# A change to a kernel

A Trainium2 kernel in raw Bass. Each change is traced through the code before it is run; then its result is given, and at the end why.

## The inputs

From the reference program:

~~~python
D_MODEL = 1024
BATCH = 1
SEQ = 512
DEPTH = 2
HEAD_DIM = 64
ROPE_DIMS = HEAD_DIM // 4
ROPE_THETA = 500000.0
Q_BLOCK = 128
CONV_W = 3
CONV_WIDTH = 512
DIFF_HEADS = 4
DIFF_V_DIM = 2 * HEAD_DIM
NSA_HEADS = 8
NSA_GROUPS = 2
NSA_HPG = NSA_HEADS // NSA_GROUPS
CMP_BLOCK = 32
CMP_STRIDE = 16
SEL_BLOCK = 64
SEL_TOPK = 16
N_LOCAL_SEL = 2
WINDOW = 512
PHI_HIDDEN = 128
BRANCH_WIDTH = 512
N_BRANCHES = 3
D_FF = 2816
ALPHA = (2 * DEPTH) ** 0.25
BETA = (8 * DEPTH) ** -0.25
LN_EPS = 1e-5
NEG = -1e30
BIG = 1e30
COL_SIZES = (CONV_WIDTH, CONV_WIDTH, CONV_WIDTH,
             DIFF_HEADS * 2 * HEAD_DIM, DIFF_HEADS * 2 * HEAD_DIM, DIFF_HEADS * DIFF_V_DIM,
             NSA_HEADS * HEAD_DIM, 6 * NSA_GROUPS * HEAD_DIM, N_BRANCHES * NSA_HEADS,
             N_BRANCHES * D_MODEL)
D_IN = sum(COL_SIZES)
SPLIT_POINTS = tuple(int(c) for c in np.cumsum(COL_SIZES)[:-1])
N_MIXERS = 2
N_A_LAYERS = (DEPTH + 1) // 2
N_B_LAYERS = DEPTH // 2
RMS_EPS = 1e-6
def setup_inputs(seed=0):
    out = dict(first_inputs(seed))
    for name, value in second_inputs(seed + 1).items():
        if name != "x":
            out[name + "_2"] = value
    return out
def setup_inputs(seed=0):
    import zlib
    import numpy as np
    out = dict(_drawn_inputs(seed))
    spreads = {}
    factors = {'diff_lambda': 2.957,
     'diff_subln': 6.569,
     'ffn_conv_b': 3.234,
     'a_gate_b_2': 8.0,
     'b_w1_2': 8.0,
     'b_w2_2': 8.0,
     'b_a0_2': 3.055,
     'b_a1_2': 3.023,
     'b_a2_2': 3.154,
     'b_gn_b_2': 8.0,
     'nsa_cmp_pos': 4.416,
     'a_conv_b_2': 3.256,
     'a_b_out_2': 3.48}
    for name, (base, spread) in spreads.items():
        noise = np.random.default_rng([zlib.crc32(name.encode()), seed]).standard_normal(out[name].shape)
        drawn = base * np.exp(spread * noise) if base else spread * noise
        out[name] = __import__('jax').numpy.asarray(drawn.astype(out[name].dtype))
    for name, factor in factors.items():
        out[name] = (out[name] * factor).astype(out[name].dtype)
    return out
~~~

## The kernel

This version passes the check below. Parts that the changes do not touch are left out, as marked.

~~~python
import concourse.bass as bass
from concourse import mybir
from concourse.alu_op_type import AluOpType as ALU
from contextlib import ExitStack
import math
import numpy as np
F32 = mybir.dt.float32
F32R = mybir.dt.float32r
ACT = mybir.ActivationFunctionType
AXX = mybir.AxisListType.X
P = 128
S = 512
# ... lines 13 to 16 left out
HD = 64
# ... lines 18 to 29 left out
RING = 4
CHUNK = 8 * P
# ... lines 32 to 65 left out
S2 = 256
MH, MT = 4, 2
MEM_TURNED = (6, 6, 6, 0)
K1_BANKS = (4, 6, 7, 5)
F2T = 4 * KT
RMS_EPS, GN_EPS = 1e-6, 64e-5
LRU_C = 8.0
K0 = math.exp(-0.5)
RC = S // P
QU = 4
# ... lines 76 to 81 stand in the diff
C_MQ, C_MK, C_MV, C_MO = 8, 8, 8, 8
HALF = F2T // 2
C_HUP, C_HDN = HALF, 2 * KT
B_MV1 = C_MV // 2 + C_MQ
B_MO = C_MV + C_MQ
B_MFF = B_MO + C_MO
C_TAIL = B_MFF + 2 * (C_HUP + C_HDN)
B_LRU = DEPTH * CPL
B_K0 = B_LRU + C_LRU_IN + C_LRU_GATE
B_LRU_OUT = B_K0 + C_MK
# ... lines 92 to 96 left out
B_R = B_V + KT
B_RWO = B_R + KT
B_TAIL1 = B_RWO + C_RWO
N_CHUNKS = B_TAIL1 + C_TAIL
SPLIT_RUNS = ((B_LRU, C_LRU_IN), (B_LRU_OUT, C_LRU_OUT + C_TAIL), (B_RWO, C_RWO + C_TAIL))
SPL = CPL - C_PHI
def n_split(c):
    if c < CPL:
        return c if c <= B_PHI else c - C_PHI
    return DEPTH * SPL + sum(min(max(c - b, 0), n) for b, n in SPLIT_RUNS)
# ... lines 107 to 119 left out
for _name, _n in (("mask1", 2 * CH), ("mask2", 2 * CH), ("upper", SUB), ("lower", SUB), ("reset", S), ("ones", P), ("sel", NHR + 30)):
# ... lines 121 to 151 left out
def build(nc, a, out, stop=None):
    ctx = ExitStack()
    with ctx:
# ... lines 155 to 166 left out
        def over(name, first, n, dt=F32):
            return nc.alloc_sbuf_tensor_at(name, [P, n, S], dt, offset=arena_base + first * S * 4)[:]
        ring, RL = both("ring", [P, RING, CHUNK])
        RHF, RH = both("rounded", [P, RING, CHUNK])
        X, XL = over("X", 0, KT), over("X_lo", 0, KT, F32R)
        AH = over("source_hi", 8, KT, F32R)
        XH, XHF = AH, AH.bitcast(F32)
        Z = over("Z", 16, 28)
        PROB, PT = Z[:, 0:8, :], Z[:, 8:12, :]
        Y, YL = over("Y", 44, 12), over("Y_lo", 44, 12, F32R)
        SCR = Y[:, 4:12, :]
        PAIR = [over(f"PAIR{b}", 56 + 4 * b, RING) for b in range(2)]
        YB = over("YB", 56, ST).rearrange("p t (h d) -> p t h d", h=DH)
        YC = over("YC", 60, HPG)
        DV = over("DV", 64, ST)
        def tiles(*parts):
            return [t[:, i, :] for t in parts for i in range(t.shape[1])]
        SWAP = over("SWAP", 68, 2)
# ... lines 185 to 187 left out
        YH = tiles(over("Y_hi_a", 28, 4, F32R), over("Y_hi", 16, 8, F32R))
        YLs = tiles(over("Y_lo_a", 44, 4, F32R), over("Y_lo_b", 24, 4, F32R), over("Y_lo_c", 36, 4, F32R))
        RS = sb("RS", [P, S])
        G0 = tiles(over("G0_a", 68, 5), over("G0_b", 53, 3))
        GATES = G0 + tiles(over("G1_a", 64, 4), over("G1_b", 32, 4), over("G2_a", 48, 4), over("G2_b", 40, 2), over("G2_c", 52, 1)) + [RS[:]]
        M, ML = G0, tiles(over("M_lo_a", 68, 5, F32R), over("M_lo_b", 53, 3, F32R))
        MR = tiles(over("M_hi", 56, KT, F32R))
        T1 = over("T1", 60, KT)
        FH, FL, FHR = over("F", 16, FT), over("F_lo", 16, FT, F32R), over("F_hi", 16 + FT, FT, F32R)
        FHRF = FHR.bitcast(F32)
        T = over("T", 8, KT)
        N, NL = over("N", 56, KT), over("N_lo", 56, KT, F32R)
        ZL2 = over("Z_lo", 16, 28, F32R)
        HW, HL = over("H", 16, HALF), over("H_lo", 16, HALF, F32R)
        HR = over("H_hi", 16 + HALF, HALF, F32R)
        HRF = HR.bitcast(F32)
        PART = over("PART", 48, KT)
        MEMT, CST2T, RELU = over("MEM", 64, 4), over("CST2", 68, 4), over("RELU", 68, 4)
        MEM_HI, MEM_LO = over("MEM_hi", 40, 4, F32R), over("MEM_lo", 52, 4, F32R)
# ... lines 207 to 209 left out
        SOLVE_TMP = nc.alloc_sbuf_tensor_at("SOLVE_TMP", [P, 2 * P], F32, offset=const_base)
        GSIG = sb("GSIG", [P, ST, 3, NH])
        CST = sb("CST", [P, NCST])
# ... lines 213 to 216 left out
        CS = sb("CS", [P, ST, NH, NCMP])
# ... lines 218 to 261 left out
        w_hi, w_lo = sem("w_hi"), sem("w_lo")
# ... lines 263 to 285 left out
        MK = Z[:, 8:12, :].rearrange("p k s -> p (k s)").rearrange("p (k s) -> p k s", k=KT)
        MV = Z[:, 12:16, :].rearrange("p k s -> p (k s)").rearrange("p (k n) -> p k n", k=2)
# ... lines 288 to 290 left out
        SPARE = RHF[:].rearrange("p j (e s) -> p (j e) s", e=2)
        VSGF = VSG[:].rearrange("p t n -> p (t n)")
        CSF = CS[:].rearrange("p t h n -> p (t h n)")
        cos0 = CCOL["cos"][0]
        MIX = [[T[:, n, :] for n in range(KT)], [SPARE[:, n, :] for n in range(KT)]]
        TW, TA_, TG = Y[0:HD, 8, :], Y[HD:P, 8, :], Y[:, 10, :]
        AR = over("AR", 8, 2 * KT).rearrange("p (a n) s -> p a n s", a=2)
        BH, KH, VH = Y[:, 0:KT, :], Z[:, 8:16, :], Z[:, 16:24, :]
        G2W = CST[:, cos0:cos0 + D]
        LEF = LE[:].rearrange("p a b c t -> p (a b c t)")
        STAGE = Y[:, 11, :].rearrange("p (i c h t) -> p i c h t", i=2, c=RC, h=2)
        SOLVE = Z[:, 24:28, :].rearrange("p k s -> p (k s)").rearrange("p (i s t) -> p i s t", i=2, s=SUB)
# ... lines 303 to 324 stand in the diff
            return PAR2[:, c + i:c + (m if n is None else i + n)]
        def cst2(name, i=0, n=None):
            c, m = C2COL[name]
            return CST2[:, c + i:c + (m if n is None else i + n)]
        par2_in = sem("par2_in")
        cst2_in = sem("cst2_in")
        mem_in = sem("mem_in")
        xr2 = sem("xr2")
        t_ready = sem("t_ready")
        rms_sq, rms_var, rms_std, rms_inv, rms_fac = [sem(f"rms_{k}") for k in ("sq", "var", "std", "inv", "fac")]
# ... lines 335 to 342 left out
        SQX = Z[:, 0:KT, :]
        MSQ = Y[:, 0:4, :].rearrange("p t n -> p (t n)").rearrange("p (k s) -> p k s", k=KT)
        MSUM = Y[:, 4, 0:S2]
        MEM_FACTOR, MEM_FACTOR_T = SOLVE_TMP[:, 0:S2], MS[:, 0, 0:2]
        KEYS1 = Z[:, 24:28, :].rearrange("p k s -> p (k s)").rearrange("p (k s) -> p k s", k=KT)
# ... lines 348 to 370 left out
        rw = {k: sem(f"rw_{k}") for k in (
            "lora_a", "g2", "exp", "hat", "gram", "ext", "cut", "out0", "out1", "in", "solved", "back", "diag", "r", "prod", "bonus", "bv", "bias",
            "tr", "tok", "g1", "g1m", "x0", "xd", "xtd", "g2g", "g2m", "z", "zc", "xt1", "xt1c", "sh", "p", "pt", "ut", "utc",
            "y", "yc", "center", "sq", "var", "root", "yn", "yt", "out", "hi", "s", "st")}
        D1 = nc.dram_tensor("diag_in", (KT, RC, 2, P, SUB), F32).ap()
        D2 = nc.dram_tensor("diag_out", (2, RC, KT // 2, 2, P, SUB), F32).ap()
# ... lines 377 to 379 left out
        def _(sp):
            for j in range(RING):
                sp.dma_start(ring[:, j, :], a["weights"][j]).then_inc(landed[j], 16)
# ... lines 383 to 388 left out
            with sp.Fori(1, N_CHUNKS // RING) as q:
                for j in range(RING):
                    sp.wait_ge(used, q * RING + (j + 1 - RING))
                    sp.dma_start(ring[:, j, :], a["weights"][bass.ds(q * RING + j, 1)]
# ... lines 393 to 398 left out
        def _(pe):
# ... lines 400 to 406 left out
            def warm(bank, n, t=CST):
                for _ in range(n):
                    mm(ps[:, bank, :], cst("mean"), t[:, 0:S], start=True, stop=True)
            def tile(t, k):
                return t[k] if isinstance(t, list) else t[:, k, :]
            def w(j, k):
                return ring[:, j, k * P:k * P + P]
            def wh(j, k):
                return RH[:, j, k * P:k * P + P]
            def wl(j, k):
                return RL[:, j, k * P:k * P + P]
            def first_quad(split, bank, hi, lo, ready, base, step=1, banks_free=None, lanes=RING - 1, before=None, skewed=False, late=None):
                def step_of(k, j):
                    pe.wait_ge(ready, base + step * (k + 1))
                    if k == 0:
                        if j == 2 and late is not None:
                            late()
                        pe.wait_ge(w_lo, split + (j + 1))
# ... lines 425 to 446 left out
            def product(split, j, bank, hi, lo, between={}):
                pe.wait_ge(w_lo, split + 1)
# ... lines 449 to 453 left out
            def tokens(split, j, part, n, bank=0):
                pe.wait_ge(w_lo, split + 1)
                for t in range(ST):
                    for e in range(2):
                        k, c = 2 * part + e, slice(t * P, t * P + P)
                        ins = three(ps[:, bank + t, 0:n], XH[:, k, c], XL[:, k, c], RH[:, j, e * 512:e * 512 + n],
                                    RL[:, j, e * 512:e * 512 + n], k == 0, k == KT - 1)
# ... lines 461 to 468 left out
            def from_block(bank):
                for b in range(ST):
                    row = cst("ident")[:, b * 32:b * 32 + 1].to_broadcast([P, P])
                    ins = mm(ps[:, bank, b * P:b * P + P], row, RS[:, 0:P], start=True, stop=True)
                return ins
            def sums(l, i):
                at = l * 2 + i
                pe.wait_ge(ln["dve"], at * LN_DVE + LN_SUM)
                mm(ps[:, 4, :], cst("mean"), RS[:], start=True, stop=False)
                by_block(7, RS[:], True, False)
# ... lines 479 to 494 left out
            def scores(l, u):
# ... lines 496 to 499 left out
                for m in ((0, 1, 2, 3) if kind == "diff" else (0, 2, 1, 3)):
                    if kind == "diff":
                        h, o = 2 * which + m // 2, (m % 2) * HD
                        q, k = Z[o:o + HD, Z_DQ + h, qi * P:W], Z[o:o + HD, Z_DK + h, 0:W]
                    else:
                        o, r = (m // 2) * HD, 2 * which + m % 2
                        q, k = Z[o:o + HD, Z_NQ + r, qi * P:W], Z[o:o + HD, Z_KS + kind, 0:W]
# ... lines 507 to 548 left out
            for l in range(DEPTH):
# ... lines 550 to 643 left out
                def branch(b, p, c):
                    pe.wait_ge(w_lo, W0 + (n_split(B_BR) + c + 1))
# ... lines 646 to 676 left out
                for i in range(2):
                    if i == 1:
                        shift(l, 1)
                    for n in range(4):
# ... lines 681 to 685 left out
                        for c in range(3):
                            f = 3 * n + c
                            pe.wait_ge(up_h, l * FT + min(8 * c + 8, FT) + 2)
                            pe.wait_ge(w_lo, W0 + (i * 12 + n_split(B_DOWN) + f + 1))
# ... lines 690 to 748 left out
            def tail(l):
# ... lines 750 to 753 left out
                def values(c):
                    half, j = c // RING, c % RING
                    pe.wait_ge(w_lo, n_split(B + c + half * C_MQ) + 1)
# ... lines 757 to 816 left out
                for h in range(2):
                    U = B + B_MFF + h * (C_HUP + C_HDN)
                    gemm(U, C_HUP, AH, NL, mup_r, l * F2T + h * HALF, SRC[f"up{l}"] if h == 0 else None, 4, 5 + 6 * l if h == 0 else None)
                    with pe.Fori(0, 2) as i:
                        for n in range(4):
                            pe.wait_ge(t_ready, i * 4 + (l * 32 + 16 + h * KT + n + 1))
                            for c in range(2):
                                j = (2 * n + c) % RING
                                pe.wait_ge(mup, l * F2T + h * HALF + 8 * c + 8)
                                pe.wait_ge(w_lo, i * 8 + (n_split(U + C_HUP) + 2 * n + c + 1))
# ... lines 827 to 921 left out
            def lora_tiles(first, end):
                for n in range(first, end):
# ... lines 924 to 926 left out
                    mm(ps[:, 1 + n % 3, :], ring[0:HD, 2, n * P:n * P + P], TW, start=True, stop=True).then_inc(lora, 1)
# ... lines 928 to 945 left out
            pe.wait_ge(rw["g2"], 1)
# ... lines 947 to 992 left out
            def bonus(n):
# ... lines 994 to 996 left out
                mm(ps[:, 4 + n % 2, :], cst2("ones"), TMP[n % 2], start=True, stop=True).then_inc(rw["bonus"], 1)
# ... lines 998 to 1013 left out
            def unit(u):
                c, L = u // 2, u % 2
                return LANES[L], 4 * L, QU * L, slice(c * CH, c * CH + CH), c
# ... lines 1017 to 1038 left out
            def decay_grams(u):
# ... lines 1040 to 1044 left out
                grams(BH, u, o + 2).then_inc(rw["g1"], 1)
# ... lines 1046 to 1049 left out
            def blocks_below(u):
# ... lines 1051 to 1054 left out
                for q in range(QU):
                    for b in (0, HD):
                        ins = mm(ps[b + SUB:b + HD, o + 1, (2 * QU + q) * SUB:(2 * QU + q) * SUB + SUB], B["g1"][b:b + SUB, q, 1, SUB:HD],
                                 B["x0"][b:b + SUB, q, :], start=True, stop=True)
                ins.then_inc(rw["z"], 1)
            def inverse(u):
# ... lines 1061 to 1063 left out
                for q in range(QU):
                    for b in (0, HD):
                        ins = mm(ps[b:b + SUB, o + 1, (3 * QU + q) * SUB:(3 * QU + q) * SUB + SUB], ZI[b + SUB:b + HD, q, :],
                                 B["xd"][b + SUB:b + HD, q, :], start=True, stop=True)
                ins.then_inc(rw["xt1"], 1)
            def right_side(u):
# ... lines 1070 to 1073 left out
                for q in range(QU):
                    for rows in (slice(0, HD), slice(HD, P)):
                        mm(ps[rows, o, q * HD:q * HD + HD], AR[rows, 1, n0 + q, t], B["sh"][rows, q, :], start=True, stop=False)
                    for rows in (slice(0, HD), slice(HD, P)):
                        ins = mm(ps[rows, o, q * HD:q * HD + HD], B["g2"][rows, q, 1, :], B["vtok"][rows, q, :], start=False, stop=True)
                ins.then_inc(rw["p"], 1)
            def solution(u):
# ... lines 1081 to 1084 left out
                for q, rows in heads():
                    ins = mm(ps[rows, o, (QU + q) * HD:(QU + q) * HD + HD], B["xt"][rows, q, :], PU[rows, 0, q, :], start=True, stop=True)
                ins.then_inc(rw["ut"], 1)
            def outputs(u):
                B, o, n0, t, c = unit(u)
                pe.wait_ge(rw["utc"], u + 1)
                for q in range(QU):
# ... lines 1092 to 1094 left out
                    for rows in (slice(0, HD), slice(HD, P)):
                        mm(ps[rows, o + 1, y], B["g2"][rows, q, 0, :], B["vtok"][rows, q, :], start=False, stop=False)
                    for rows in (slice(0, HD), slice(HD, P)):
                        ins = mm(ps[rows, o + 1, y], B["g1"][rows, q, 0, :], PU[rows, 1, q, :], start=False, stop=True)
                ins.then_inc(rw["y"], 1)
                if c < NC - 1:
                    if u >= 2:
                        pe.wait_ge(rw["out"], u - 1)
                    for q in range(QU):
                        for rows in (slice(0, HD), slice(HD, P)):
                            mm(ps[rows, o + 2, q * HD:q * HD + HD], B["bktok"][rows, 0, q, :], PU[rows, 1, q, :], start=True, stop=False)
                        for rows in (slice(0, HD), slice(HD, P)):
                            ins = mm(ps[rows, o + 2, q * HD:q * HD + HD], B["bktok"][rows, 1, q, :], B["vtok"][rows, q, :], start=False, stop=True)
# ... lines 1108 to 1135 left out
            for u in range(RU):
# ... lines 1137 to 1139 left out
                    turn_tokens(u + 1)
                solution(u)
                if after:
                    decay_grams(u + 1)
                outputs(u)
                if after:
                    blocks_below(u + 1)
                    key_grams(u + 1)
                    inverse(u + 1)
# ... lines 1149 to 1154 stand in the diff
            gemm(B_RWO, C_RWO, AH, YL, t_ready, 32, SRC["rwo"], before=(QU, last_turned), skewed=True,
                 late=lambda: pe.wait_ge(rw["out"], RU - 1))
            rms_out(8)
            tail(1)
        @block.scalar
        def _(act):
            av = nc.scalar.activation
            def round_chunk(quad, j):
                act.wait_ge(landed[j], quad * 16 + 16)
                av(RH[:, j, :], ring[:, j, :], ACT.Copy).then_inc(w_hi, 1)
            def ahead(quad, j, end=None):
                if end is None or quad * RING + j + 3 < end:
                    round_chunk(quad + (j + 3) // RING, (j + 3) % RING)
            def last_slot(quad):
                round_chunk(quad, RING - 1)
            def round_run(quad, before):
                act.wait_ge(used, before)
                for j in range(RING - 1):
                    round_chunk(quad, j)
# ... lines 1174 to 1181 left out
            def layer_norm(l, i, bias, following):
# ... lines 1183 to 1188 left out
                av(RS[:, 0:P], QSUM[:, 0:P], ACT.Sqrt, bias=cst("eps")).then_inc(s["act"], 1)
# ... lines 1190 to 1212 left out
            for j in range(RING - 1):
                round_chunk(0, j)
# ... lines 1215 to 1221 left out
            for l in range(DEPTH):
# ... lines 1223 to 1225 left out
                for j in range(RING):
# ... lines 1227 to 1229 left out
                    av(Z[:, j, :], ps[:, j, :], ACT.Copy).then_inc(zc, 1)
                def pairs(g):
# ... lines 1232 to 1237 left out
                    for h in (0, HD):
                        for a in (0, ROPE_HALF):
                            src, dst = h + a, h + ROPE_HALF - a
                            act.dma_start(PAIR[g % 2][dst:dst + ROPE_HALF, :, :], Z[src:src + ROPE_HALF, first:first + RING, :]).then_inc(rot[g % 2], 16)
                def exchange():
                    act.wait_ge(rope, l * NR + R_KC + 1)
                    for r in range(2):
                        act.dma_start(SWAP[(1 - r) * HD:(1 - r) * HD + HD, :, :], Z[r * HD:r * HD + HD, Z_KC:Z_VC + 1, :]).then_inc(kv_swap, 16)
                with act.Fori(1, Z_DQ // RING) as i:
                    for j in range(RING):
                        act.wait_ge(used, C + i * RING + (j + 1))
                        ahead(Q + i, j)
                        av(Z[:, bass.ds(i * RING + j, 1), :], ps[:, j:j + 1, :], ACT.Copy).then_inc(zc, 1)
                for g in range(len(ROPE_GROUPS)):
                    q, first = Z_DQ // RING + g, ROPE_GROUPS[g][0]
                    for j in range(RING):
                        act.wait_ge(used, C + q * RING + (j + 1))
                        ahead(Q + q, j)
                        av(Z[:, first + j, :], ps[:, j, :], ACT.Copy).then_inc(zc, 1)
# ... lines 1257 to 1259 left out
                def passed(c):
                    act.wait_ge(used, C + c + 1)
                    if not B_PHI <= c + 3 < B_DV:
                        round_chunk(Q + (c + 3) // RING, (c + 3) % RING)
# ... lines 1264 to 1301 left out
                for u in range(NU):
# ... lines 1303 to 1330 left out
                    if U_SEL + 4 <= u < U_SEL + 8:
                        c = u - (U_SEL + 4)
                        av(YH[c], Y[:, c, :], ACT.Copy).then_inc(y_hi, 1)
# ... lines 1334 to 1394 left out
            def root(i, bank=5, cols=S):
                act.wait_ge(rms_var, i + 1)
                av(RS[:, 0:cols], ps[:, bank, 0:cols], ACT.Sqrt, bias=par2("rms_eps")).then_inc(rms_std, 1)
# ... lines 1398 to 1540 left out
            def lru_tiles(*tiles):
                for n in tiles:
                    act.wait_ge(scaled, 4 + n + 1)
                    av(Z[:, n, :], Z[:, n, :], ACT.Gelu_apprx_tanh if n < KT else ACT.Identity, bias=par2("b_in", n, 1)).then_inc(lru_in, 1)
# ... lines 1545 to 1578 left out
            def lru_out_high(*tiles):
                for n in tiles:
                    act.wait_ge(lru_dve, KT + 8 * (n // 4) + 4 + n % 4 + 1)
                    av(AH[:, n, :], Z[:, 16 + n, :], ACT.Copy).then_inc(src_hi, 1)
            LRU_OUT_QUAD = B_LRU_OUT // RING
            for half in range(2):
# ... lines 1585 to 1588 left out
                for n in tiles:
                    av(Z[:, 8 + n, :], Y[:, n, :], ACT.Tanh, scale=LRU[:, 2, n:n + 1]).then_inc(lru_ea, 1)
# ... lines 1591 to 1593 left out
                for n in tiles:
                    av(N[:, n, :], Y[:, n, :], ACT.Exp, scale=LRU[:, 1, n:n + 1]).then_inc(lru_ea, 1)
                    av(Y[:, n, :], Y[:, n, :], ACT.Exp, scale=LRU[:, 3, n:n + 1]).then_inc(lru_ea, 1)
                if half:
                    lru_out_high(2, 3)
                for n in tiles:
                    act.wait_ge(lru_dve, KT + 8 * half + n % 4 + 1)
                    av(Z[:, 8 + n, :], Z[:, 8 + n, :], ACT.Sqrt).then_inc(lru_m, 1)
            round_chunk(LRU_OUT_QUAD, 0)
            lru_out_high(4, 5)
            round_chunk(LRU_OUT_QUAD, 1)
            lru_out_high(6, 7)
            round_chunk(LRU_OUT_QUAD, 2)
# ... lines 1607 to 1624 left out
            av(G2W, ring[:, 3, :], ACT.Copy).then_inc(rw["g2"], 1)
# ... lines 1626 to 1635 left out
            for n in range(KT):
# ... lines 1637 to 1642 left out
                av(Y[:, n, :], ps[:, 4 + n % 3, :], ACT.Sigmoid, bias=par2("a0", n, 1)).then_inc(la, 1)
            def exps(n):
# ... lines 1645 to 1651 left out
                av(Y[:, 8 + n % 2, :], Y[:, n, :], ACT.Identity, scale=par2("k_a", n, 1), bias=GB[:, n:n + 1]).then_inc(rw["exp"], 1)
# ... lines 1653 to 1656 left out
            def diagonal(n):
# ... lines 1658 to 1660 left out
                for h in range(2):
                    for b in range(P // SUB):
                        rows = slice(b * SUB, b * SUB + SUB)
# ... lines 1664 to 1669 left out
            def solve_in(i):
                for j in range(2):
                    act.wait_ge(rw[f"out{j}"], (i + 1) * KT // 4 * 16)
                for c in range(RC):
                    act.dma_start(SOLVE[c * P // RC:(c + 1) * P // RC, i].rearrange("p s t -> p (s t)"),
                                  D1[4 * i:4 * i + 4, c].rearrange("n h (b s) t -> n (h b) (s t)", b=P // SUB)).then_inc(rw["in"], 16)
# ... lines 1676 to 1686 left out
            def solved(i):
                act.wait_ge(rw["solved"], i + 1)
                act.dma_start(D2[i].rearrange("c n h (b s) t -> (c n h b) (s t)", b=P // SUB),
# ... lines 1690 to 1708 left out
            def unit(u):
                c, L = u // 2, u % 2
                return LANES[L], 4 * L, QU * L, slice(c * CH, c * CH + CH)
            def tokens_copied(u):
                B, o, n0, t = unit(u)
                act.wait_ge(rw["tr"], 2 * u + 1)
                av(B["bktok"].rearrange("p a q c -> p (a q c)"), ps[:, o, :], ACT.Copy)
                act.wait_ge(rw["tr"], 2 * u + 2)
                av(B["vtok"].rearrange("p q c -> p (q c)"), ps[:, o + 1, 0:QU * HD], ACT.Copy).then_inc(rw["tok"], 1)
            def below_copied(u):
                B, o, n0, t = unit(u)
                act.wait_ge(rw["z"], u + 1)
                for b in (0, HD):
                    rows = slice(b + SUB, b + HD)
                    ins = av(ZI[rows].rearrange("p q j -> p (q j)"), ps[rows, o + 1, 2 * QU * SUB:3 * QU * SUB], ACT.Copy)
                ins.then_inc(rw["zc"], 1)
            def inverse_copied(u):
                B, o, n0, t = unit(u)
                act.wait_ge(rw["xt1"], u + 1)
                x = ps[:, o + 1, 3 * QU * SUB:4 * QU * SUB].rearrange("p (q j) -> p q j", q=QU)
                for b in (0, HD):
                    ins = av(B["xt"][b:b + SUB, :, SUB:HD], x[b:b + SUB], ACT.Copy)
# ... lines 1731 to 1755 left out
                else:
                    ins.then_inc(src_hi, QU)
            tokens_copied(0)
            below_copied(0)
            inverse_copied(0)
            for u in range(RU):
                after = u + 1 < RU
                right_copied(u)
                if u >= 1:
# ... lines 1765 to 1789 stand in the diff
            output_high(RU - 1)
            last_slot(B_RWO // RING)
            act.dma_start(MK, D3).then_inc(keys_moved, 16)
            av(MNH, MN, ACT.Copy).then_inc(mem_hi, 1)
            out_tiles(B_RWO, 8, gain(1, 1))
            root(8, 5, P)
            tail(1)
        @block.vector
        def _(dve):
            v = nc.vector
            tt, ts, stt = v.tensor_tensor, v.tensor_scalar, v.scalar_tensor_tensor
            def remainder(lo, whole, hi, done, each=1):
                tt(lo, whole, hi, ALU.subtract).then_inc(done, each)
            def layer_norm(l, i, gain, bias, done, each):
                s, at = ln, l * 2 + i
                def less(*tiles):
                    for n in tiles:
                        tt(X[:, n, :], X[:, n, :], ps[:, 4, :], ALU.subtract)
                def low(n):
                    if at == 2 * DEPTH - 1:
                        dve.wait_ge(src_hi, HI0 + SRC["lru_in"] + n + 1)
                        stt(NL[:, n, :], X[:, n, :], par2("ln", n, 1), XHF[:, n, :], ALU.mult, ALU.subtract).then_inc(src_lo, 1)
                    else:
                        dve.wait_ge(s["hi"], at * KT + n + 1)
                        stt(XL[:, n, :], X[:, n, :], par(bias, n, 1), XHF[:, n, :], ALU.add, ALU.subtract).then_inc(done, each)
                dve.wait_ge(s["act"], at * LN_ACT + LN_MSQ)
                dve.wait_ge(s["sums"], at * LN_SUMS + LN_SQMEAN)
                tt(QSUM[:, 0:P], ps[:, 5, 0:P], SQ[KT % 2][:, 0:P], ALU.subtract).then_inc(s["dve"], 1)
                less(0)
                dve.wait_ge(s["act"], at * LN_ACT + LN_STD)
                v.reciprocal(RS[:, 0:P], RS[:, 0:P]).then_inc(s["dve"], 1)
# ... lines 1821 to 1834 left out
            def whole_residual(l, i, ready, each, done):
# ... lines 1836 to 1847 left out
                for n in range(RING):
                    tt(X[:, n, :], X[:, n, :], SHIFT, ALU.subtract).then_inc(s["xc"], 1)
# ... lines 1850 to 1852 left out
                def ahead_of(n):
                    stt(X[:, n, :], xl[:, n, :], ALPHA, SHIFT, ALU.mult, ALU.subtract)
# ... lines 1855 to 1857 left out
                tt(RS[:], X[:, 0, :], X[:, 1, :], ALU.add)
                squares(1)
                ahead_of(RING)
                for n in (2, 3):
                    dve.drain()
                    tt(RS[:], RS[:], X[:, n, :], ALU.add)
                    squares(n)
                for n in range(RING, KT):
# ... lines 1866 to 1870 left out
                    if n < KT - 2:
                        dve.drain()
                        ins = tt(RS[:], RS[:], X[:, n, :], ALU.add)
# ... lines 1874 to 1919 left out
            v.memset(RS[:], 0.0).then_inc(zeros, 1)
            for n in range(KT):
                dve.wait_ge(src_hi, n + 1)
                remainder(XL[:, n, :], X[:, n, :], XHF[:, n, :], x_ready, 2)
# ... lines 1924 to 1926 left out
            for l in range(DEPTH):
# ... lines 1928 to 1937 left out
                for c in range(4):
                    tt(SCR[:, 4 + c, :], Z[:, Z_AC + c, :], Z[:, Z_AV + c, :], ALU.mult)
                dve.drain()
                for c in range(4):
                    ts(Y[:, c, :], SCR[:, 4 + c, :], par("conv_a", 8 + c, 1), None, ALU.mult)
                for k in (1, 0):
                    dve.drain()
                    for c in range(4):
                        y = Y[:, c, 2 - k:S]
                        stt(y, SCR[:, 4 + c, 0:S - 2 + k], par("conv_a", 4 * k + c, 1), y, ALU.mult, ALU.add)
                dve.drain()
                for c in range(4):
                    tt(Y[:, c, :], Y[:, c, :], Z[:, Z_AB + c, :], ALU.mult)
                dve.drain()
                def turn(g):
                    first, r0, parts = ROPE_GROUPS[g]
                    dve.wait_ge(rot[g % 2], (l * 2 + g // 2 + 1) * 64)
                    for a, b in parts:
                        pair, z = PAIR[g % 2][:, a:b, :], Z[:, first + a:first + b, :]
# ... lines 1957 to 1964 left out
                for kv in range(2):
                    for half in range(2):
                        p0 = PCOL["pos"][0] + kv * CMP_BLOCK + half * CMP_STRIDE
                        for g in range(NG):
                            for odd in range(2):
                                r = slice(odd * HD, odd * HD + HD)
                                src = Z[r, Z_KC + kv, :] if g == odd else SWAP[r, kv, :]
# ... lines 1972 to 1998 left out
                def compressed_maxima():
                    v.tensor_reduce(CM[:, 0, :], csf, AXX, ALU.max)
                    dve.drain()
                    tt(csf, csf, CM[:, 0, :].unsqueeze(2).to_broadcast([P, ST * NH, NCMP]), ALU.subtract).then_inc(cs_step, 1)
# ... lines 2003 to 2059 left out
                def diff_low():
                    for c in range(4):
                        dve.wait_ge(y_hi, l * Y_N + 8 + c + 1)
                        stt(YLs[4 + c], ps[:, 4 + c, :], LAM[:, 2 * HD + 6:2 * HD + 7], YH[4 + c].bitcast(F32),
                            ALU.mult, ALU.subtract).then_inc(y_lo, 1)
                def merged_low(n):
                    dve.wait_ge(y_hi, l * Y_N + 12 + n + 1)
                    stt(ML[n], M[n], 0.5, MR[n].bitcast(F32), ALU.mult, ALU.subtract).then_inc(y_lo, 1)
# ... lines 2068 to 2118 left out
            def low_of(gain, base):
                def part(n):
                    dve.wait_ge(src_hi, HI0 + base + n + 1)
                    stt(NL[:, n, :], X[:, n, :], gain[:, n:n + 1], XHF[:, n, :], ALU.mult, ALU.subtract).then_inc(src_lo, 1)
                return part
            def residual(i, lo=None):
                dve.wait_ge(rms_std, i + 1)
                v.reciprocal(RS[:, 0:P], RS[:, 0:P]).then_inc(rms_inv, 1)
# ... lines 2127 to 2143 left out
            def remainders(lo, whole, base, first=0, end=KT):
                for n in range(first, end):
                    dve.wait_ge(src_hi, HI0 + base + n + 1)
                    remainder(lo[:, n, :], whole[:, n, :], XHF[:, n, :], src_lo)
            def gain(l, i):
                return par2("ln", (l * 6 + i) * KT, KT)
            def tail(l):
# ... lines 2151 to 2154 left out
                for n in range(KT):
                    dve.wait_ge(used, B + RING + n + 1)
                    tt(Z[:, n, :], ps[:, n, :], RS[:], ALU.mult).then_inc(scaled, 1)
# ... lines 2158 to 2179 left out
                for h in range(2):
                    U = B + B_MFF + h * (C_HUP + C_HDN)
                    def up(i, bank):
                        for j in range(RING):
                            dve.wait_ge(used, i * RING + (U + j + 1))
                            stt(RELU[:, j, :], ps[:, bank + j, :], 0.0, RS[:], ALU.max, ALU.mult).then_inc(mup_r, 1)
# ... lines 2186 to 2203 left out
            def lru_scaled(*tiles):
                for n in tiles:
                    dve.wait_ge(used, B_LRU + n + 1)
                    tt(Z[:, n, :], ps[:, n if n < KT else n % RING, :], RS[:], ALU.mult).then_inc(scaled, 1)
# ... lines 2208 to 2268 left out
            for half in range(2):
# ... lines 2270 to 2275 left out
                for n in tiles:
                    dve.wait_ge(lru_ea, 12 * half + 4 + 2 * (n % 4) + 1)
                    stt(Z[:, 8 + n, :], N[:, n, :], 1.0, Z[:, 8 + n, :], ALU.add, ALU.mult).then_inc(lru_dve, 1)
                if half:
                    lru_low(2)
                for n0 in (4 * half, 4 * half + 2):
# ... lines 2282 to 2291 left out
                    for n in pair:
                        tt(Z[:, 16 + n, :], Z[:, 16 + n, :], Z[:, n, :], ALU.mult).then_inc(lru_dve, 1)
# ... lines 2294 to 2303 left out
            def mixed(m, mu, n):
                stt(MIX[m % 2][n], Y[:, n, :], par2("mu", mu * KT + n, 1), N[:, n, :], ALU.mult, ALU.add).then_inc(mix, 1)
            ts(GB[:], par2("k_a"), -1.0, 1.0, ALU.mult, ALU.add)
            inverse_root(7)
            for n0 in range(0, KT, 2):
                for n in (n0, n0 + 1):
                    stt(N[:, n, :], X[:, n, :], gain(1, 0)[:, n:n + 1], RS[:], ALU.mult, ALU.mult)
                dve.drain()
                for n in (n0, n0 + 1):
                    tt(Y[:, n, 1:S], N[:, n, 0:S - 1], N[:, n, 1:S], ALU.subtract)
                    ts(Y[:, n, 0:1], N[:, n, 0:1], -1.0, None, ALU.mult)
# ... lines 2315 to 2326 left out
            def decay(n):
                dve.wait_ge(lw, n + 1)
                t = TMP[n % 2]
# ... lines 2330 to 2333 left out
                tt(MID[:, 2, n, :], t4[:, :, CH - 1], t4[:, :, CH // 2 - 1], ALU.subtract)
                tt(N[:, n, :].rearrange("p (c t) -> p c t", c=NC), t4, t4[:, :, CH // 2 - 1:CH // 2].to_broadcast([P, NC, CH]),
                   ALU.subtract).then_inc(cum, 1)
# ... lines 2337 to 2342 left out
            for n in range(KT):
# ... lines 2344 to 2349 left out
                tt(k, k, Y[:, 8 + n % 2, :], ALU.mult)
# ... lines 2351 to 2358 left out
            def r_hat(n):
# ... lines 2360 to 2364 left out
                stt(TMP[n % 2], AR[:, 0, n, :], par2("r_k", n, 1), KH[:, n, :], ALU.mult, ALU.mult).then_inc(rw["prod"], 1)
# ... lines 2366 to 2369 left out
            def solve(i, first, end):
                m = SOLVE[:, i]
                for s in range(first, end):
                    if s == 0:
                        v.memset(m.rearrange("p s t -> p (s t)")[:, ::SUB + 1], 1.0)
                        dve.drain()
                    rows, cols = SUB - 1 - s, s + 1
                    t = SOLVE_TMP[:, 0:rows * cols].rearrange("p (t r) -> p t r", t=rows)
                    tt(t, m[:, s, s + 1:SUB].unsqueeze(2).to_broadcast([P, rows, cols]),
                       m[:, s, 0:cols].unsqueeze(1).to_broadcast([P, rows, cols]), ALU.mult)
                    dve.drain()
                    ins = tt(m[:, s + 1:SUB, 0:cols], m[:, s + 1:SUB, 0:cols], t, ALU.add)
                    if s == SUB - 2:
# ... lines 2383 to 2386 left out
            solve(0, 0, SUB - 1)
            for n in range(KT):
# ... lines 2389 to 2393 left out
                solve(1, 6 * n, min(6 * n + 6, SUB - 1))
            bonus_value(KT - 2)
            bonus_value(KT - 1)
            def unit(u):
                c, L = u // 2, u % 2
                return LANES[L], 4 * L, QU * L, slice(c * CH, c * CH + CH), c
# ... lines 2400 to 2439 left out
            def output_low(u):
# ... lines 2441 to 2445 left out
                ins = tt(YL[:, n0:n0 + QU, t], BH[:, n0:n0 + QU, t], XHF[:, n0:n0 + QU, t], ALU.subtract)
# ... lines 2447 to 2458 left out
            masked(0, 2, "g1", "mask1", "g1", "g1m")
            blocks_turned(0)
            masked(0, 0, "g2g", "mask2", "g2", "g2m")
            blocks_turned(1)
            for u in range(RU):
# ... lines 2464 to 2474 left out
                if after:
                    if u == 0:
                        dve.wait_ge(rw["back"], 32)
                    masked(u + 1, 2, "g1", "mask1", "g1", "g1m")
                if u >= 1:
                    normed(u - 1)
                if u < 2 * (NC - 1):
                    state(u)
                if u >= 2:
# ... lines 2484 to 2489 stand in the diff
            variance(RU - 1)
            normed(RU - 1)
            gated(RU - 1)
            output_low(RU - 1)
            mem_low(1)
            squares(8)
            tail(1)
        @block.gpsimd
        def _(pool):
            def remainder(split, j):
                pool.wait_ge(w_hi, split + 1)
                nc.gpsimd.tensor_tensor(RL[:, j, :], ring[:, j, :], RH[:, j, :].bitcast(F32), ALU.subtract).then_inc(w_lo, 1)
            def remainders(split, quads):
                with pool.Fori(0, quads) as i:
                    for j in range(RING):
                        remainder(split + i * RING + j, j)
            for l in range(DEPTH):
                W0 = l * SPL
                remainders(W0, B_DV0 // RING)
                remainder(W0 + n_split(B_DV0), B_DV0 % RING)
                for c in range(B_DV, B_MERGE):
                    remainder(W0 + n_split(c), c % RING)
                remainders(W0 + n_split(B_MERGE), (CPL - B_MERGE) // RING)
            for first, n in SPLIT_RUNS[:2]:
                remainders(n_split(first), n // RING)
            for n in range(KT):
                pool.wait_ge(rw["ext"], n + 1)
                d = STAGE[:, n % 2].rearrange("p c h t -> p (c h) t")
                nc.gpsimd.tensor_tensor(d, d, cst2("upper").unsqueeze(1).to_broadcast([P, 2 * RC, SUB]), ALU.mult).then_inc(rw["cut"], 1)
            pool.wait_ge(rw["hat"], KT)
            for L in range(2):
                nc.gpsimd.memset(LANES[L]["sh"], 0.0)
            for u in range(RU):
# ... lines 2523 to 2528 left out
                nc.gpsimd.tensor_tensor(B["x0"], DIAG[c][:, n0:n0 + QU, :], cst2("lower").unsqueeze(1).to_broadcast([P, QU, SUB]),
                                        ALU.mult).then_inc(rw["x0"], 1)
                pool.wait_ge(rw["xd"], u + 1)
                if u < 2:
                    if u == 0:
                        pool.wait_ge(rw["r"], KT)
                    for b in (0, HD):
                        nc.gpsimd.memset(B["xt"][b + SUB:b + HD, :, 0:SUB], 0.0)
                    pool.drain()
                else:
                    pool.wait_ge(rw["ut"], u - 1)
                for b in range(P // SUB):
                    rows, at = slice(b * SUB, b * SUB + SUB), b % 2 * SUB
                    ins = nc.gpsimd.tensor_copy(B["xt"][rows, :, at:at + SUB], B["xd"][rows])
# ... lines 2543 to 2549 stand in the diff
def _blocks(w, nk):
    t = _tiles(w)
    t = np.concatenate([t, np.zeros((t.shape[0], P, nk - t.shape[2], P), w.dtype)], axis=2) if nk > t.shape[2] else t
    return t.reshape(t.shape[0], P, nk * P)
def _rows(w):
    k, n = w.shape
    full = np.zeros((k, 512), w.dtype)
    full[:, :n] = w
    return full.reshape(k // 256, 2, P, 512).transpose(0, 2, 1, 3).reshape(k // 256, P, CHUNK)
# ... lines 2559 to 2604 left out
        first, second = rows(kv[:, D:])
# ... lines 2606 to 2627 left out
def second_constants():
# ... lines 2629 to 2631 left out
    b, t = np.arange(SUB)[None], np.arange(CH)[None]
    part = {
        "mask1": np.concatenate([r % CH <= t, np.ones((P, CH))], axis=1), "mask2": np.concatenate([r % CH <= t, r % CH < t], axis=1),
        "upper": r % SUB < b, "lower": r % SUB >= b, "reset": np.tile((np.arange(S) % CH != 0)[None], (P, 1)),
# ... lines 2636 to 2677 left out
~~~

## The check

Each version is built for the chip and then run in the instruction-level simulator with its race detector on. The run must end, and the outputs must be finite and agree with the reference within bounds. A version can fail by a data race, a semaphore race, a deadlock, NaN or inf, wrong values, a read of memory that it has not written, or a refusal by the build. The simulator fills memory that was never written with NaN and refuses most reads of bytes that still belong to an earlier tile.

## Change 1, to the kernel above

~~~diff
--- before.py
+++ after.py
@@ -76,6 +76,7 @@
 CH = 64
 NC = S // CH
 RU = NC * KT // QU
+U_WO = 3
 SUB = 32
 C_LRU_IN, C_LRU_GATE, C_LRU_OUT = 16, 4, 8
 C_RKV, C_LORA, C_RWO = 24, 4, 8
@@ -303,22 +304,26 @@
         DIAG = [t.rearrange("p (e n t) -> p e n t", e=2, n=KT)[:, e]
                 for t in (VSGF[:, 0:S], VSGF[:, S:2 * S], LEF[:, 0:S], LEF[:, S:2 * S]) for e in range(2)]
         BLOCKS = [Y[:, 8, i * QU * SUB:(i + 1) * QU * SUB].rearrange("p (q t) -> p q t", q=QU) for i in range(4)]
-        ZI = Y[:, 9, 0:QU * SUB].rearrange("p (q t) -> p q t", q=QU)
+        ZI = CSF[:, 2 * QU * HD:2 * QU * HD + QU * SUB].rearrange("p (q t) -> p q t", q=QU)
+        XT0 = CSF[:, 2 * QU * HD + QU * SUB:3 * QU * HD + QU * SUB]
         PU = RS[:].rearrange("p (a q i) -> p a q i", a=2, q=QU)
         YTOK = [SPARE[:, 6, i * QU * HD:(i + 1) * QU * HD].rearrange("p (q i) -> p q i", q=QU) for i in range(2)]
         YSQ = SPARE[:, 7, 0:QU * HD].rearrange("p (q i) -> p q i", q=QU)
         GN1, GN2, GN3 = [SPARE[:, 7, QU * HD + i * QU:QU * HD + i * QU + QU] for i in range(3)]
+        TMP = [RS[:], over("TMP", 72, 1)[:, 0, :]]
         LANES = []
         for L in range(2):
-            g1, g2, bktok, rest = [(SPARE if L == 0 else Z)[:, i + (0 if L == 0 else 24), :] for i in range(4)]
+            if L == 0:
+                g1, g2, bktok, vtok, xt = Y[:, 11, :], TMP[1], Y[:, 9, :], SOLVE_TMP[:, 0:QU * HD], XT0
+            else:
+                g1, g2, bktok, vtok, xt = Z[:, 24, :], Z[:, 25, :], Z[:, 26, :], Z[:, 27, 0:QU * HD], Z[:, 27, QU * HD:2 * QU * HD]
             LANES.append(dict(
                 g1=g1.rearrange("p (q a t) -> p q a t", q=QU, a=2), g2=g2.rearrange("p (q a t) -> p q a t", q=QU, a=2),
                 bktok=bktok.rearrange("p (a q c) -> p a q c", a=2, q=QU),
-                vtok=rest[:, 0:QU * HD].rearrange("p (q c) -> p q c", q=QU), xt=rest[:, QU * HD:2 * QU * HD].rearrange("p (q t) -> p q t", q=QU),
+                vtok=vtok.rearrange("p (q c) -> p q c", q=QU), xt=xt.rearrange("p (q t) -> p q t", q=QU),
                 x0=BLOCKS[L], xd=BLOCKS[2 + L],
                 sh=CSF[:, L * QU * HD:(L + 1) * QU * HD].rearrange("p (q i) -> p q i", q=QU)))
         ROWS = VSGF[:, 0:P]
-        TMP = [RS[:], over("TMP", 72, 1)[:, 0, :]]
         STATE = PAR[:, 0:KT * HD].rearrange("p (n i) -> p n i", n=KT)
         def par2(name, i=0, n=None):
             c, m = P2COL[name]
@@ -1149,6 +1154,7 @@
                 if u >= 1:
                     turn_output(u - 1)
             pe.wait_ge(rw["yc"], RU - 1)
+            warm(0, 2)
             def last_turned():
                 turn_output(RU - 1)
                 warm(4, 2)
@@ -1765,25 +1771,21 @@
                     output_squared(u - 1)
                 if after:
                     tokens_copied(u + 1)
-                else:
-                    round_chunk(B_RWO // RING, 0)
                 solution_copied(u)
                 if u >= 1:
                     output_root(u - 1)
                 if u in (1, 2):
                     bias(2 * u + 2)
                     bias(2 * u + 3)
+                if U_WO <= u < U_WO + RING - 1:
+                    round_chunk(B_RWO // RING, u - U_WO)
                 output_copied(u)
                 if after:
                     below_copied(u + 1)
-                else:
-                    round_chunk(B_RWO // RING, 1)
                 if u >= 2:
                     output_high(u - 2)
                 if after:
                     inverse_copied(u + 1)
-                else:
-                    round_chunk(B_RWO // RING, 2)
             output_high(RU - 2)
             output_squared(RU - 1)
             output_root(RU - 1)
@@ -2484,6 +2486,9 @@
                     output_low(u - 2)
                 if after:
                     masked(u + 1, 0, "g2g", "mask2", "g2", "g2m")
+                if U_WO <= u < U_WO + RING - 1:
+                    dve.wait_ge(w_hi, n_split(B_RWO) + u - U_WO + 1)
+                    tt(RL[:, u - U_WO, :], ring[:, u - U_WO, :], RHF[:, u - U_WO, :], ALU.subtract).then_inc(w_lo, 1)
             gated(RU - 2)
             centered(RU - 1)
             output_low(RU - 2)
@@ -2543,7 +2548,8 @@
                 ins.then_inc(rw["xtd"], 1)
                 pool.wait_ge(rw["xtd"], u + 1)
             first, n = SPLIT_RUNS[2]
-            remainders(n_split(first), n // RING)
+            remainder(n_split(first) + RING - 1, RING - 1)
+            remainders(n_split(first) + RING, n // RING - 1)
 def _tiles(w):
     k, n = w.shape
     return w.reshape(k // P, P, n // P, P).transpose(2, 1, 0, 3)
~~~

### Trace

1. Hunks, in order.
 - `U_WO = 3`.
 - Views: `ZI` moves from `Y[:, 9]` to `CSF`; `XT0` is new in `CSF`; `TMP` is defined earlier. Lane 0 leaves `SPARE[0..3]`: `g1` goes to `Y[:, 11]`, `g2` to `TMP[1]`, `bktok` to `Y[:, 9]`, `vtok` to `SOLVE_TMP`, `xt` to `XT0`. Lane 1 keeps `Z[24..27]`.
 - PE: `warm(0, 2)` into PSUM bank 0 after `yc >= 15`.
 - Scalar: three `round_chunk` calls move from u=15 to u=3, 4, 5 (`w_hi`, `RH` slots 0 to 2).
 - Vector: at u=3, 4, 5 it waits on `w_hi`, writes `RL` slots 0 to 2 and increments `w_lo`.
 - GpSimd: makes the remainder for slot 3 only, then the later quads.

2. Sizes. `RU = 8*8//4 = 16`, `QU*HD = 256`, `QU*SUB = 128`. In `CSF`, `sh` takes 0:256 and 256:512, `ZI` takes 512:640 and `XT0` takes 640:896. `CS` is `[P, ST, NH, NCMP]`; with 4 token tiles, 8 heads and (512-32)/16+1 = 31 blocks, that is 992 columns. All fits and nothing overlaps. `Y[:, 9]`, `Y[:, 11]` and `TMP[1]` are 512 wide, as the three rearranges need (4*2*64). `SOLVE_TMP` is `[P, 256]`, exactly `vtok`.

3. `Y[:, 11]` is also `STAGE`. Can `masked(0, 2, "g1", ...)` overwrite it while a DMA to `D1` still reads it? `solve_in(1)` waits on each `out{j}` for `(1+1)*8//4*16 = 64`, four full DMA completions per half. Only then does it load `SOLVE`, and Vector's `solve(1, ...)` works on that load. It ends at n=5 (steps 30 to 31), before `masked(0, ...)` in Vector order. The `STAGE` writers come before those DMAs. Closed, given that the left-out start of `solve(1, ...)` waits for the load.

4. `TMP[1]` held the bonus product: `stt(TMP[n % 2], ...)`, read by the PE in `bonus(n)`, last at n=7. Vector runs `bonus_value(KT - 1)` before the first `masked(0, 0, "g2g", ...)`. Its body is left out, but it takes the value of PE bonus 7, counted by `rw["bonus"]`. Scalar's `bias` calls for tiles 4 to 7 come at u=1 and 2, so four values must outlive the two `TMP` buffers; they cannot be stored there. No printed line of the unit loop names `TMP[1]`. `TMP[0]` is `RS`, already `PU`.

5. `Y[:, 9]` as `bktok`: last earlier use is `tt(k, k, Y[:, 8 + n % 2, :], ALU.mult)` at n=7. `tokens_copied(0)` writes after `rw["tr"]`, whose transposes take the finished keys. `ZI`, the other former user, has moved away, and `BLOCKS` is only `Y[:, 8]`. Closed.

6. `SOLVE_TMP` as `vtok`: does Scalar write it while Vector's solve still uses it? `solved(1)` waits `rw["solved"] >= 2`. No `solved` call appears from `tokens_copied(0)` through the loop, while Vector's `rw["back"] >= 32` at u=0 needs both halves sent. So `solved(1)` precedes `tokens_copied(0)`, and the write follows the solve. The other user is `MEM_FACTOR`. The solve's largest step, 16*16 = 256 columns, already destroyed any value held there, so none survives into the loop. The placement at `const_base` is left out; another tensor over those bytes, written between the solve and the loop, cannot be excluded from print.

7. `XT0`: GpSimd clears its lower-left part at u=0 and copies the diagonal blocks; Scalar writes `B["xt"][b:b + SUB, :, SUB:HD]`. All four blocks of each head are written before `solution(0)`, under the same lane names. `ZI` rows b+32 to b+64 are written by `below_copied` before `inverse` reads those same rows. No unwritten read follows.

8. Early rounding. `RH` slots 0 to 2 are `SPARE[0..5]`. Lane 0 no longer uses them; `YTOK`, `YSQ` and `GN*` sit in `SPARE[6]` and `[7]`, slot 3, which is still rounded after the loop. The older tenant `MIX[1]` was read by products before the units, and Scalar at u=3 has waited on later PE units. `round_chunk` waits `landed[j] >= quad*16+16`. The sync engine issues these loads once the preceding chunks count in `used`; they are the `B_R` chunks, finished before the units because the units need `r`. A later load of the slot needs `used` of this chunk, so `landed` cannot run ahead.

9. Does Vector deadlock on `w_hi`? At u=3 it waits `n_split(B_RWO)+1`. Scalar reaches that round after `solution_copied(3)` and `output_root(2)`. Vector's `normed(2)`, earlier in the same iteration, already needs `output_root(2)`. `tokens_copied(4)` and `solution_copied(3)` need PE work whose Vector inputs come before the end of Vector's iteration 3. The round itself waits only for the load. u=4 and u=5 repeat this with +2 and +3; at u=15 no such wait remains.

10. `w_lo` now has two engines. Could GpSimd's slot 3 increment meet the wait for slot 0? It needs `w_hi >= split+4`, which comes from `last_slot`, after Scalar's `output_high(15)`, which depends on Vector work of unit 15, after the three increments of u=3 to 5. So the order is Vector +1, +2, +3, then GpSimd +4. The previous two runs' GpSimd increments were all waited for by the PE before `B_RWO`. Then `remainders(split+4, n//4-1)` keeps the count: 1 + 4*(n//4-1) by GpSimd plus 3 is n.

11. The Vector subtraction reads `ring` and `RHF`, both starting at partition 0, and writes the `RL` view over `ring` element for element. The `w_hi` wait orders it after Scalar's read. The Trainium skill (VectorE) warns about two SBUF inputs in different quadrants; here the quadrant is the same. It needs no result from the preceding Vector instruction.

12. `warm(0, 2)`: bank 0 is lane 0's `o`. `solution_copied(14)` is its late reader, and `outputs(14)` waits `rw["utc"]` 15 before the PE goes on. The masks and token copies of unit 14 precede that too. Is `turn_output(14)` in bank 0? Its body is left out, but `turn_output(RU - 1)` is followed at once by `warm(4, 2)`, so lane 1's turned result cannot live in bank 4, its `o`. By the lane formula `4 * L`, lane 0's is not in bank 0. The Trainium skill (PSUM) makes two engines on one bank and quadrant an error; no reader of bank 0 is left. The operands `mean` and `CST[:, 0:S]` are those of the existing warm calls.

13. Weighing. Counts, sizes and orders close. The riskiest new access is `vtok` in `SOLVE_TMP`: `rw["solved"]` before `tokens_copied(0)` closes its race, while the unseen neighbours of `const_base` leave some doubt. The forecast is that the run ends with correct values.

Verdict before the run: it passes the check (chance of passing: 80 in 100).

### Result

The version read memory that it had not written, or went out of bounds.

~~~text
RuntimeError: Attempt to read data for sbuf tensor rounded (id: 9) accessed memory that's potentially conflicting with
  - rounded_r_50 (line 164, 
~~~

## Trying a fix

The message refuses a read through the tensor `rounded` of bytes that belong to `rounded_r_50`; line 164 is attached to the latter, lies in a left-out part, and the message is cut after it. `both("rounded", ...)` gives two views of the same bytes, `RHF` and `RH`. `round_chunk` writes `RH[:, j, :]` at u=3, and the new Vector `tt` then reads the same slot as `RHF[:, u - U_WO, :]`. The order is right, since `w_hi` is waited for, but the name is that of the earlier tenant. The repair must read through the tensor that was written, viewed as F32. GpSimd's `remainder` already does so with `RH[:, j, :].bitcast(F32)`; `XHF` is likewise a bitcast. Rounding into `RHF` instead would lose the F32R output. No other printed line shows this slip.

~~~diff
--- before.py
+++ after.py
@@ -2489,5 +2489,5 @@
                 if U_WO <= u < U_WO + RING - 1:
                     dve.wait_ge(w_hi, n_split(B_RWO) + u - U_WO + 1)
-                    tt(RL[:, u - U_WO, :], ring[:, u - U_WO, :], RHF[:, u - U_WO, :], ALU.subtract).then_inc(w_lo, 1)
+                    tt(RL[:, u - U_WO, :], ring[:, u - U_WO, :], RH[:, u - U_WO, :].bitcast(F32), ALU.subtract).then_inc(w_lo, 1)
             gated(RU - 2)
             centered(RU - 1)
~~~

The subtraction now reads the tensor that `round_chunk` wrote, in the form that GpSimd's `remainder` already uses, so the refusal should go. Bytes, counts and waits are unchanged, and no space is added. What remains is what the first fault may have hidden: `vtok` in `SOLVE_TMP`, whose neighbours at `const_base` are not printed, and the two engines that increment `w_lo`. The orders found for both hold, so a pass is likely. Chance of passing: 85 in 100.

The patched version passed the check.

The run confirms the view as the fault: the patched version passes (not run on a chip). The patch quiets the check: same bytes, same subtraction, same waits, no order added. It gives up nothing of the change, and no other printed line needs mending. That `RHF` and `RH` share their bytes rests on the left-out body of `both`, though the run agrees. `vtok` in `SOLVE_TMP` and the shared `w_lo` passed only together with the rest.

## Why change 1 failed

The deciding rule is the check's, and the run bears it out: most reads, this Vector one among them, must go through the tensor that last wrote the bytes, even where another tensor shares the address. Before the change GpSimd's `remainder` made these remainders and read `RH` with a bitcast, which protected the lines. On a chip the failing version would likely read the rounded values it wants, since the semaphore orders it after Scalar's write, so only the checker objects (not run).

The trace in hindsight. Step 11 missed the fault. It checked partitions, quadrant and the `w_hi` order, but never asked under which name the bytes had been written, as if two aliases of one buffer were interchangeable. Step 8 had noted that the rounding fills `RH` slots 0 to 2 and did not carry that on. The GpSimd line that this subtraction replaces, and `XHF`, printed the contrast; before the change, `RHF` is used in print only to build `SPARE`.

Step 12 answers for the left-out body of `turn_output`; the patched version keeps `warm(0, 2)`, and its pass agrees with the answer. Step 13 forecast correct values, which was wrong, and put its doubt in the wrong place: it called `vtok` in `SOLVE_TMP` the riskiest new access, yet the patched version keeps that, and the refused read is the one step 11 had cleared.

To carry over. When a read is added or moved and its buffer has two tensor names, check that the read uses the name under which the bytes were last written, with a bitcast where another dtype is needed. Right bytes and right semaphore order do not satisfy a checker that tracks the tensor.
